# A change to a kernel

A Trainium2 kernel in raw Bass. Each change is traced through the code before it is run; then its result is given, and at the end why.

## The inputs

From the reference program:

~~~python
D_MODEL = 1024
BATCH = 1
SEQ = 512
DEPTH = 1
D_RNN = 1024
N_RNN_BLOCKS = 8
RNN_BLOCK = D_RNN // N_RNN_BLOCKS
CONV_WIDTH = 4
LRU_C = 8.0
HEAD_DIM = 64
N_Q_HEADS = 16
N_KV_HEADS = 4
Q_PER_KV = N_Q_HEADS // N_KV_HEADS
D_ATTN = N_Q_HEADS * HEAD_DIM
D_KV = N_KV_HEADS * HEAD_DIM
WINDOW = 128
BLOCK = 128
ROPE_DIM = HEAD_DIM // 4
ROPE_THETA = 500000.0
NORM_EPS = 1e-6
OFF_RNN_X = 0
OFF_RNN_G = OFF_RNN_X + D_RNN
OFF_Q = OFF_RNN_G + D_RNN
OFF_K = OFF_Q + D_ATTN
OFF_V = OFF_K + D_KV
OFF_ATTN_G = OFF_V + D_KV
OFF_MERGE_R = OFF_ATTN_G + D_ATTN
OFF_MERGE_A = OFF_MERGE_R + D_MODEL
D_IN = OFF_MERGE_A + D_MODEL
DEPTH_2 = 2
N_MIXERS = 2
N_HEADS = 16
GROUP = N_HEADS // N_KV_HEADS
IDX_HEADS = 8
IDX_DIM = 64
TOPK_MAX = 256
Q_BLOCK = 128
ROPE_THETA_2 = 10000.0
CONV_WIDTH_2 = 3
FFN_HIDDEN = int(math.ceil(8 * D_MODEL / 3 / 256) * 256)
N_A = (DEPTH_2 + 1) // 2
N_B = DEPTH_2 // 2
Q_COLS = N_HEADS * HEAD_DIM
K_COLS = N_KV_HEADS * HEAD_DIM
KI_COLS = IDX_DIM
def setup_inputs(seed=0):
    out = dict(first_inputs(seed))
    for name, value in second_inputs(seed + 1).items():
        if name != "x":
            out[name + "_2"] = value
    return out
def setup_inputs(seed=0):
    import zlib
    import numpy as np
    out = dict(_drawn_inputs(seed))
    spreads = {}
    factors = {'norm_g': 7.012,
     'conv_b': 3.225,
     'lru_b_a': 8.0,
     'lru_b_x': 8.0,
     'attn_sinks': 8.0,
     'norm1_g_2': 4.044,
     'norm2_g_2': 6.439,
     'attn_q_norm_g_2': 8.0,
     'attn_k_norm_g_2': 8.0,
     'idx_k_ln_g_2': 8.0,
     'idx_k_ln_b_2': 8.0}
    for name, (base, spread) in spreads.items():
        noise = np.random.default_rng([zlib.crc32(name.encode()), seed]).standard_normal(out[name].shape)
        drawn = base * np.exp(spread * noise) if base else spread * noise
        out[name] = __import__('jax').numpy.asarray(drawn.astype(out[name].dtype))
    for name, factor in factors.items():
        out[name] = (out[name] * factor).astype(out[name].dtype)
    return out
~~~

## The kernel

This version passes the check below. Parts that the changes do not touch are left out, as marked.

~~~python
from contextlib import ExitStack, contextmanager
import math
import numpy as np
import concourse.bass as bass
from concourse import mybir
F32 = mybir.dt.float32
F32R = mybir.dt.float32r
I32 = mybir.dt.int32
ACT = mybir.ActivationFunctionType
ALU = mybir.AluOpType
AXX = mybir.AxisListType.X
P = 128
S = 512
KC = 8
NB = S // P
BIG = KC * S
HD = 64
NKV = 4
TILE = KC * P
HALF = TILE // 2
# ... lines 21 to 46 left out
        at, n = CST[name]
# ... lines 48 to 64 left out
def first_rope_tables():
    half = 8
# ... lines 67 to 73 left out
def stream_plan():
# ... lines 75 to 77 left out
    ga, gr, mr = 28, 8, 36
    plan += [("w_in", ga), ("w_in", ga + 1)]
    for pair in FILL:
# ... lines 81 to 105 left out
FILL = [[("gr", 0), ("gr", 1)], [("gr", 2), ("gr", 3)], [("ga", 2), ("ga", 3)], [("gr", 4), ("gr", 5)],
# ... lines 107 to 112 left out
T_AO2 = T_QKV2 + 17
T_FFN0 = T_AO2 + 8
T_CONV = T_FFN0 + 2 * FFN_CHUNKS + 24
T_CONVB = T_CONV + 16
T_CO = T_CONVB + 8
T_FFN1 = T_CO + 8
# ... lines 119 to 124 left out
class Tile:
    def __init__(self, t0, i=0):
        self.t0, self.i = t0, i
        self.n = i * 4 + t0
        self.slot = t0 % 4
        self.turn = i + t0 // 4
        self.bank = t0 % 2
        self.uses = i * 2 + t0 // 2
    def next(self):
        return Tile(self.t0 + 1, self.i)
class Tally:
    def __init__(self, sem):
        self.sem, self.n = sem, 0
    def up(self, instruction, by=1):
# ... lines 139 to 156 left out
def build(nc, x, stream, ada, crow, lru_w, prm, cst, rope1, pos, out):
    with ExitStack() as ctx:
        base = (nc.sbuf_base + 31) // 32 * 32
        cursor = [base]
        def at(name, cols, where=None, dt=F32):
            if where is None:
                where = cursor[0]
                cursor[0] += (cols * 4 + 31) // 32 * 32
            return nc.alloc_sbuf_tensor_at(name, [P, cols], dt, offset=where)
        unit = [base + k * BIG * 4 for k in range(8)]
        cursor[0] = base + 8 * BIG * 4
        X = at("X", BIG, unit[0])
        H_hi = at("H_hi", BIG, unit[1], F32R)
        H_lo = at("H_lo", BIG, unit[2], F32R)
        U = at("U", BIG, unit[3])
        MG = at("MG", BIG, unit[3])
        MG_hi = at("MG_hi", BIG, unit[3], F32R)
        R = at("R", BIG, unit[4])
        YR_hi = at("YR_hi", BIG, unit[4], F32R)
        MG_lo = at("MG_lo", BIG, unit[4], F32R)
        Q = at("Q", BIG, unit[5])
        YA_hi = at("YA_hi", BIG, unit[5], F32R)
        I = at("I", BIG, unit[6])
# ... lines 180 to 192 left out
        A_hi = [at("A0_hi", BIG, unit[3], F32R), at("A1_hi", BIG, unit[5], F32R)]
# ... lines 194 to 198 left out
        W_hi = at("W_hi", 4 * HALF, dt=F32R)
        W_lo = at("W_lo", 4 * HALF, dt=F32R)
        KD = at("KD", NKV * S)
        V = at("V", NB * 2 * P)
        AW = at("AW", 4 * ADA_W)
        CROW = at("CROW", ADA_W)
        CS = at("CS", CST_COLS)
        PR = at("PR", PRM_COLS)
        MOD = at("MOD", 2 * 48)
# ... lines 208 to 213 stand in the diff
        PT1 = at("PT1", 2 * S, roped)
        sb1 = cursor[0]
        SB1 = at("SB1", 2 * 4 * 2 * P)
        KI = at("KI", S, sb1)
        WIS = at("WIS", S, sb1 + S * 4)
        WI = at("WI", NB * 8, sb1 + S * 8)
        XC = at("XC", S, sb1 + S * 12)
        SQ = at("SQ", 2 * S, unit[7] + S * 24)
# ... lines 222 to 224 left out
        SS = at("SS", S, unit[7] + S * 20)
# ... lines 226 to 232 left out
        G1 = at("G1", 2 * S)
        y2 = cursor[0]
        Y2 = at("Y2", 2 * S)
# ... lines 236 to 242 left out
        ps = [ctx.enter_context(nc.psum_tensor(f"bank{b}", [P, S], F32)) for b in range(8)]
        def sem(name):
            return ctx.enter_context(nc.semaphore(name))
# ... lines 246 to 251 left out
        hi_done, lo_done, used = sem("hi_done"), sem("lo_done"), sem("used")
        bank_free = [sem("bank_free0"), sem("bank_free1")]
# ... lines 254 to 256 left out
        prm_done = sem("prm_done")
        x_new, sq_done, ss_step = sem("x_new"), sem("sq_done"), sem("ss_step")
        var_done, root_done, rinv_done = sem("var_done"), sem("root_done"), sem("rinv_done")
        stat_mm, t1_done, h_hi_done, h_lo_done = sem("stat_mm"), sem("t1_done"), sem("h_hi_done"), sem("h_lo_done")
# ... lines 261 to 267 stand in the diff
        qraw, rot_mm, rope_done, v_done = sem("qraw"), sem("rot_mm"), sem("rope_done"), sem("v_done")
        x1_zero, half_in = sem("x1_zero"), [sem(f"half_in{k}") for k in range(3)]
        head_in, head_sq = sem("head_in"), sem("head_sq")
        ki_raw, ki_centred, ki_copy, ki_sq = sem("ki_raw"), sem("ki_centred"), sem("ki_copy"), sem("ki_sq")
# ... lines 272 to 280 left out
        fn_done, prod_done, a_hi_done, a_lo_done = sem("fn_done"), sem("prod_done"), sem("a_hi_done"), sem("a_lo_done")
# ... lines 282 to 294 left out
        def ch(t, j, n=S):
            return t[:, ds(j * S, n)]
        SPN = COL[:, 0:8]
        def gcol(layer, which, j):
            return COL[:, ds(j + (24 + 16 * layer + 8 * which), 1)]
        def mod(layer, m, j):
            return MOD[:, ds(j + (48 * layer + 8 * m), 1)]
# ... lines 302 to 314 left out
        def _(sp):
            def raw(tile, waits=True):
# ... lines 317 to 320 left out
            def ada_load(a_static, a, waits=True):
                if waits:
                    sp.wait_ge(ada_used, a - 3)
                slot = a_static % 4
# ... lines 325 to 382 left out
            for j in range(KC):
                sp.wait_ge(x_final, j + 1)
                sp.dma_start(out[:, j * S:(j + 1) * S], ch(X, j)).then_inc(out_done, 16)
            sp.wait_ge(out_done, 16 * KC)
        @block.tensor
        def _(pe):
            def linear(tile, hi, lo, chunks=KC, first=None, between=None, own=True):
                dst = ps[tile.bank][:]
                free = tile.uses if own else tile.uses - 1
                if not (isinstance(free, int) and free == 0):
                    pe.wait_ge(bank_free[tile.bank], free)
                for half in range(2):
                    sl = (2 * tile.slot + half) % 4
                    pe.wait_ge(lo_done, tile.n * 2 + (half + 1))
                    ks = range(4 * half, min(4 * half + 4, chunks))
                    for k in ks:
                        if first is not None:
                            pe.wait_ge(*first(k))
                        c = sl * HALF + (k % 4) * P
                        wh, wl = W_hi[:, c:c + P], W_lo[:, c:c + P]
                        pe.matmul(dst, wh, ch(hi, k), start=(k == 0), stop=False)
                        pe.matmul(dst, wh, ch(lo, k), start=False, stop=False)
                        mm = pe.matmul(dst, wl, ch(hi, k), start=False, stop=(k == chunks - 1))
                        if k == ks[-1]:
                            mm.then_inc(used, 1)
                        if between is not None:
                            between(k)
            def values(tile, between=None):
                nxt = tile.next()
                pe.wait_ge(bank_free[tile.bank], tile.uses)
                pe.wait_ge(bank_free[nxt.bank], nxt.uses)
                hi2, lo2 = (t[:, :].rearrange("p (t c) -> p t c", t=2) for t in (W_hi, W_lo))
                for k in range(KC):
                    if k % 4 == 0:
                        pe.wait_ge(lo_done, nxt.n * 2 + (k // 4 + 1))
                    c = (k // 4) * HALF + (k % 4) * P
                    wh, wl = hi2[:, :, c:c + P], lo2[:, :, c:c + P]
                    for n in range(NB):
                        dst = ps[n // 2][:, (n % 2) * 256:(n % 2 + 1) * 256].rearrange("p (t c) -> p t c", t=2)
                        hh, hl = (t[:, k * S + n * P:k * S + (n + 1) * P] for t in (H_hi, H_lo))
                        pe.matmul(dst, hh, wh, start=(k == 0 and n % 2 == 0), stop=False, skip_group_check=True)
                        pe.matmul(dst, hh, wl, start=False, stop=False, skip_group_check=True)
                        mm = pe.matmul(dst, hl, wh, start=False, stop=(k == KC - 1), skip_group_check=True)
                    if k % 4 == 3:
# ... lines 427 to 436 stand in the diff
                    pe.wait_ge(h_hi_done, 8 * idx + k + 1)
                    at = [((2 * tile.slot + k // 4) % 4) * HALF + (k % 4) * P for tile in (a, b)]
                    for dst, c in zip((ps[bank], ps[b.bank]), at):
                        pe.matmul(dst[:], W_hi[:, c:c + P], ch(H_hi, k), start=(k == 0), stop=False)
                        pe.matmul(dst[:], W_lo[:, c:c + P], ch(H_hi, k), start=False, stop=False)
                    pe.wait_ge(h_lo_done, 8 * idx + k + 1)
                    mm = pe.matmul(ps[bank][:], W_hi[:, at[0]:at[0] + P], ch(H_lo, k), start=False, stop=(k == 7))
                    if k % 4 == 3:
                        mm.then_inc(used, 1)
                    mm = pe.matmul(ps[b.bank][:], W_hi[:, at[1]:at[1] + P], ch(H_lo, k), start=False, stop=(k == 7))
                mm.then_inc(used, 2)
            def square_sums(z, parts, last, need=None):
                pe.wait_ge(*(need or ((sq_done, 8 * z + 8) if last else (ss_step, 8 * z + 8 - len(parts)))))
                for i, squares in enumerate(parts):
                    for n in range(NB):
                        c = 4 * i + n
                        mm = pe.matmul(ps[4][:, c:c + 1], squares[:, n * P:(n + 1) * P], cs("sel_all"),
                                       start=(c == 0 and not last), stop=(last and n == NB - 1), skip_group_check=True)
                if last:
                    mm.then_inc(stat_mm, 1)
            def stat_rows(at_col, bank):
                for n in range(NB):
                    mm = pe.transpose(ps[bank][:, n * P:(n + 1) * P],
                                      VC[:, at_col + n:at_col + n + 1].to_broadcast([P, P]), cs("ident"))
                return mm
            def busy(n, tile):
                if tile is None:
                    pe.wait_ge(ones_done, 1)
                    w, moving = MG_hi[:, 0:P], MG_hi[:, 0:S]
                else:
                    pe.wait_ge(lo_done, tile.n * 2 + 1)
                    at = 2 * tile.slot % 4 * HALF
                    w, moving = W_hi[:, at:at + P], W_hi[:, at:at + S]
                for _ in range(n):
                    pe.matmul(ps[7][:], w, moving, start=True, stop=True)
            def busy_heads(n):
                pe.wait_ge(lo_done, T_AO2 * 2 + 1)
                at = 2 * (T_AO2 % 4) % 4 * HALF
                for _ in range(n):
# ... lines 476 to 481 stand in the diff
                square_sums(z, (ch(SQ, 1),), True, need)
                busy(4, tile)
                pe.wait_ge(rinv_done, z + 1)
                stat_rows((z % 2) * 24 + 16, 2).then_inc(stat_mm, 1)
                busy(5, tile)
            def gates(i):
# ... lines 488 to 491 left out
                else:
                    pe.wait_ge(lru_in, 16)
                    pe.wait_ge(u_raw, 2)
                pe.matmul(ps[3][:], LW[:, j * P:(j + 1) * P], ch(U, j), start=True, stop=True)
                pe.matmul(ps[4][:], LW[:, (KC + j) * P:(KC + j + 1) * P], ch(U, j),
                          start=True, stop=True).then_inc(gate_mm, 1)
            def qk(s, heads=range(4)):
                g, n, keys = STEPS[s]
                w = len(keys) * P
                for h in heads:
                    m = 4 * (s - 16) + h
                    half, chunk = h % 2, 2 * g + h // 2
# ... lines 504 to 513 left out
                    mm = pe.matmul(dst, Q[rows, chunk * S + n * P:chunk * S + (n + 1) * P],
                                   KD[rows, k0:k0 + w],
                                   start=True, stop=True)
                    mm.then_inc(qk_mm, 1)
            def spread(s):
# ... lines 519 to 521 left out
                for h in range(4):
                    odd, c = h % 2, (s % 2) * 24 + 16 + h
                    mm = pe.matmul(ps[6][odd * HD:(odd + 1) * HD, (2 + h // 2) * P:(3 + h // 2) * P],
                                   SM[:, c:c + 1].to_broadcast([P, HD]), cs("ident"), start=True, stop=True)
                mm.then_inc(spread_mm, 1)
            def turn_probs(s):
# ... lines 528 to 539 left out
                for c in range(len(keys)):
# ... lines 541 to 544 left out
                    for h in range(4):
                        src = (s % 2) * 4 * width + h * w + c * P
                        to = (h % 2 * 2 + h // 2) * P
                        mm = pe.transpose(ps[banks[c]][:, to:to + P], SB[:, src:src + P], cs("ident"))
                    mm.then_inc(pt_mm, 1)
            def pv(s):
# ... lines 551 to 558 left out
                for c, kb in enumerate(keys):
# ... lines 560 to 564 left out
                    for odd in range(2):
                        mm = pe.matmul(ps[6][odd * HD:(odd + 1) * HD, 0:2 * P], V[:, at_col:at_col + HD],
# ... lines 567 to 569 left out
            def first_sums():
                pe.wait_ge(consts_in, 16)
                pe.wait_ge(ss_step, 7)
                for n in range(NB):
                    mm = pe.matmul(ps[4][:, n:n + 1], SS[:, n * P:(n + 1) * P], cs("sel_all"), start=True, stop=True)
                mm.then_inc(stat_mm, 1)
            def raw_chunk(tile, dst, k):
# ... lines 577 to 579 left out
                wh, wl = W_hi[:, c:c + P], W_lo[:, c:c + P]
# ... lines 581 to 584 left out
                mm = pe.matmul(dst[:], wh, ch(YR_lo, k), start=False, stop=(k == KC - 1))
# ... lines 586 to 665 left out
            def head_columns(squares, at_col, bank):
                for n in range(NB):
                    mm = pe.matmul(ps[bank][:, at_col + 2 * n:at_col + 2 * n + 2], squares[:, n * P:(n + 1) * P],
                                   cs("sel_head"), start=True, stop=True)
                return mm
            def head_rows(i):
                pe.wait_ge(krinv, i + 1)
                pe.wait_ge(krow_used, i)
                for n in range(NB):
                    for k in range(2):
                        c = 24 * i + 8 + 2 * n + k
                        mm = pe.matmul(ps[2][k * 64:(k + 1) * 64, n * P:(n + 1) * P],
# ... lines 678 to 683 left out
            def index(n, k):
# ... lines 685 to 692 left out
                for h in (2 * chunk, 2 * chunk + 1):
# ... lines 694 to 698 left out
                    mm = pe.matmul(ps[(5, 7)[h % 2]][:, at_col:at_col + w],
# ... lines 700 to 703 left out
            def in_qi1(k):
                if k == 3:
# ... lines 706 to 708 left out
                    for n in range(NB):
                        mm = pe.transpose(ps[5][:, n * 8:(n + 1) * 8], WIS[64:72, n * P:(n + 1) * P],
# ... lines 711 to 785 left out
            pe.wait_ge(bank_free[0], Tile(T_AO2 + T_AO2 % 2).uses)
            pe.wait_ge(bank_free[1], Tile(T_AO2 + 1 - T_AO2 % 2).uses)
# ... lines 788 to 805 left out
                    qk(s + 2)
            pv(31)
            pe.wait_ge(pt_out, PT_OUT(32))
            pe.wait_ge(pt_dve, 8)
# ... lines 810 to 822 stand in the diff
                else:
                    body(0, first)
                if sums is not None:
                    body(1, None, sums)
# ... lines 827 to 830 left out
            def ffn(t_first, layer, idx, pairs0):
                for kind, t0, bodies, _ in ffn_parts(t_first, layer):
                    if kind[0] == "gu":
                        segment(t0, bodies, H_hi, H_lo, pair=idx if kind[1] == 0 else None)
                    else:
                        g = kind[1]
                        need = pairs0 + sum(FFN_GROUPS[:g])
                        segment(t0, bodies, A_hi[g % 2], A_lo[g % 2], FFN_GROUPS[g],
                                first=lambda k, need=need: (a_lo_done, need + k + 1),
                                sums=4 if layer == 0 and g == 2 else None)
            ffn(T_FFN0, 0, 2, 16)
            norm_stat(4, Tile(T_CONV))
# ... lines 843 to 849 stand in the diff
            def split_hi(tile, halves=range(2), fn=ACT.Copy):
                act.wait_ge(raw_in[tile.slot], tile.turn * 16 + 16)
                for half in halves:
                    sl = (2 * tile.slot + half) % 4
                    if not (isinstance(tile.n, int) and 2 * tile.n + half < 4):
                        act.wait_ge(used, tile.n * 2 + (half - 3))
                    c = tile.slot * TILE + half * HALF
                    act.activation(W_hi[:, sl * HALF:(sl + 1) * HALF], RAW[:, c:c + HALF], fn).then_inc(hi_done, 1)
            def ready(tile):
                act.wait_ge(used, tile.n * 2 + 2)
            def square(k, c, source=X):
                if not (isinstance(c, int) and c < 2):
                    act.wait_ge(ss_step, c - 1)
                act.activation(ch(SQ, k % 2 if isinstance(k, int) else 0), ch(source, k), ACT.Square).then_inc(sq_done, 1)
            def root(z, w):
# ... lines 865 to 872 stand in the diff
                    if shift is None:
                        ins = act.copy(ch(H_hi, k), ch(G1, k % 2))
                    else:
                        ins = act.activation(ch(H_hi, k), ch(G1, k % 2), ACT.Identity, bias=shift(k))
                    ins.then_inc(h_hi_done, 1)
            def gate_fn(tile, fn, p, dst=None):
                ready(tile)
                if not (isinstance(p, int) and p < 2):
                    act.wait_ge(prod_done, p - 1)
                par = p % 2 if isinstance(p, int) else dst
                act.activation(ch(G1, par), ps[tile.bank][:], fn).then_inc(fn_done, 1)
            def product_hi(dst, p, par):
                act.wait_ge(prod_done, p + 1)
                act.copy(dst, ch(Y2, par)).then_inc(a_hi_done, 1)
# ... lines 887 to 889 left out
            act.activation(VK[:, 0:1], MG_hi[:, 0:1].bitcast(F32), ACT.Sqrt)
            split_hi(Tile(0))
            for k in range(KC):
                if k % 2 == 0:
                    act.wait_ge(x_in[k // 2], 16)
                act.activation(ch(YA_hi, k), ch(X, k), ACT.Copy, scale=pr("norm_g", k)).then_inc(raw_hi_done, 1)
                act.activation(ch(R, k), ch(X, k), ACT.Square).then_inc(sq_done, 1)
# ... lines 897 to 901 left out
            for k in range(KC):
# ... lines 903 to 907 left out
                act.copy(ch(H_hi, k), ch(G1, k % 2)).then_inc(h_hi_done, 1)
            act.copy(SS[:, :], ps[2][:]).then_inc(rows_out, 1)
            def gates_out(i):
                j = U_ORDER[i]
                act.wait_ge(gate_mm, i + 1)
                act.activation(ch(R, j), ps[3][:], ACT.Sigmoid, bias=pr("b_a", j)).then_inc(gate_out, 1)
                act.activation(ch(I, j), ps[4][:], ACT.Sigmoid, bias=pr("b_x", j)).then_inc(gate_out, 1)
            def u_out(t):
# ... lines 916 to 919 left out
                act.activation(ch(U, t), bank[:], ACT.Identity, scale=pr("conv_w", 24 + t),
                               bias=pr("conv_b", t)).then_inc(u_raw, 1)
# ... lines 922 to 981 left out
            def exps(s):
# ... lines 983 to 987 left out
                for h in range(4):
# ... lines 989 to 992 left out
                    else:
                        act.activation(SB[:, a:a + w], SB[:, a:a + w], ACT.Exp, bias=SM[:, m + 4 + h:m + 5 + h],
                                       scale=q_scale(n, 4 * g + h),
# ... lines 996 to 1024 left out
            def ga_out(t, j):
# ... lines 1026 to 1030 left out
                act.sem_inc(bank_free[t % 2], 1)
            ga_n = [0]
            act.wait_ge(crow_in, 16)
            act.activation(CROW[:], CROW[:], ACT.Silu).then_inc(crow_done, 1)
# ... lines 1035 to 1039 left out
            def fn_free(t):
                fn_count[0] += 1
                act.wait_ge(fn_done, fn_count[0])
                act.sem_inc(bank_free[t % 2], 1)
# ... lines 1044 to 1061 left out
            for s in range(16):
# ... lines 1063 to 1071 left out
                if s:
                    heads_hi(s - 1)
                    fill_hi(s - 1, 1)
                if s < 15:
# ... lines 1076 to 1097 stand in the diff
            with act.Fori(0, 4) as i:
                pair_body(T_MA, i, ACT.Sigmoid, 16, MG_hi, 16)
            for k in range(KC):
                split_hi(Tile(T_WO + k + 1))
# ... lines 1102 to 1105 left out
                act.activation(ch(SQ, 0), ch(X, k), ACT.Square).then_inc(sq_done, 1)
                act.wait_ge(ss_step, 8 + 2 * k)
                act.activation(ch(SQ, 1), ch(X, k), ACT.Square, scale=pr("final_g", k)).then_inc(sq_done, 1)
# ... lines 1109 to 1117 left out
            def index_keys_out():
                tile = Tile(T_QKV2)
                ready(tile)
                act.copy(ch(QR, 0), ps[PAIR_BANK][:]).then_inc(ki_raw, 1)
                act.mul(WIS[64:72, :], ps[PAIR_BANK][64:72, :], 8 ** -0.5 * HD ** -0.5).then_inc(wi_done, 1)
                act.wait_ge(ki_raw, 1)
                act.wait_ge(wi_done, 1)
                act.sem_inc(bank_free[tile.bank], 1)
            def index_keys_centred():
                act.wait_ge(ki_centred, 1)
                act.copy(XC[:, :], ps[2][:]).then_inc(ki_copy, 1)
                act.activation(ch(SQ, 0), ps[2][:], ACT.Square).then_inc(ki_sq, 1)
                act.wait_ge(wi_mm, 1)
                act.copy(WI[:, :], ps[5][:, 0:32]).then_inc(wi_done, 1)
# ... lines 1132 to 1198 left out
            for s in range(16, 32):
# ... lines 1200 to 1204 left out
                probs_out(s, (2,) if s == 27 else None)
                if s > 17:
                    heads_hi(s - 2)
                if s == 27:
# ... lines 1209 to 1230 stand in the diff
                    elif kind[1] < 2:
                        with act.Fori(0, bodies) as i:
                            for q in range(4):
                                split_hi(Tile(t0 + q + 1, i))
                    elif layer == 0:
                        residual_squares(t0, c0)
# ... lines 1237 to 1239 left out
            ffn(T_FFN0, 0, 24, 32)
            root(4, 1)
            norm_hi(3, lambda k: mod(1, 0, k), Tile(T_CONV + 2))
            pair_body(T_CONV, 0, ACT.Copy, 24 + 22, None, 24 + 22, True)
            with act.Fori(1, 4) as i:
                pair_body(T_CONV, i, ACT.Copy, 24 + 22, None, 24 + 22)
            with act.Fori(0, 2) as i:
# ... lines 1247 to 1262 stand in the diff
                    fnn += 2 * bodies
                elif kind[1] < 2:
                    with act.Fori(0, bodies) as i:
                        for q in range(4):
# ... lines 1267 to 1271 left out
        def _(pool):
            pool.memset(MG_hi[:, 0:S].bitcast(F32), 1.0).then_inc(ones_done, 1)
# ... lines 1274 to 1278 left out
            def low_half(tile, half):
                sl = (2 * tile.slot + half) % 4
                pool.wait_ge(hi_done, tile.n * 2 + (half + 1))
                c = tile.slot * TILE + half * HALF
                w = slice(sl * HALF, (sl + 1) * HALF)
                pool.tensor_tensor(W_lo[:, w], RAW[:, c:c + HALF], W_hi[:, w], ALU.subtract).then_inc(lo_done, 1)
            pool.wait_ge(lo_done, 6)
# ... lines 1286 to 1288 left out
            for j in range(KC):
                pool.wait_ge(gate_out, 2 * KC)
# ... lines 1291 to 1333 left out
            def y_region(t, s):
                g, n, _ = STEPS[s]
                return t[:, :].rearrange("p (k t) -> p k t", t=S)[:, 2 * g:2 * g + 2, n * P:(n + 1) * P]
            for s in range(16, 31):
# ... lines 1338 to 1343 stand in the diff
            def link(ins):
                chain.up(ins)
                dve.wait_ge(dve_chain, chain.n)
            def split_lo(tile, halves=range(2)):
                for half in halves:
                    sl = (2 * tile.slot + half) % 4
                    dve.wait_ge(hi_done, tile.n * 2 + (half + 1))
                    c = tile.slot * TILE + half * HALF
                    w = slice(sl * HALF, (sl + 1) * HALF)
                    dve.tensor_tensor(W_lo[:, w], RAW[:, c:c + HALF], W_hi[:, w], ALU.subtract).then_inc(lo_done, 1)
            def ready(tile):
                dve.wait_ge(used, tile.n * 2 + 2)
# ... lines 1356 to 1379 left out
            def variance(z, w):
                dve.wait_ge(stat_mm, STAT_COLS(z))
                dve.sem_inc(ss_step, 1)
                a = (z % 2) * 24
                dve.tensor_scalar(VC[:, a:a + 4 * w], ps[4][:, 0:4 * w], EPS, None, ALU.add).then_inc(var_done, 1)
            def inverse(z, w):
                dve.wait_ge(root_done, z + 1)
                a = (z % 2) * 24
                v, r, t = VC[:, a:a + 4 * w], VC[:, a + 16:a + 16 + 4 * w], VC[:, a + 8:a + 8 + 4 * w]
                link(dve.reciprocal(r, t))
                link(dve.tensor_tensor(t, v, r, ALU.mult))
                link(dve.scalar_tensor_tensor(out=t, in0=t, scalar=-0.5, in1=r, op0=ALU.mult, op1=ALU.mult))
                dve.scalar_tensor_tensor(out=r, in0=t, scalar=1.5, in1=r, op0=ALU.add, op1=ALU.mult).then_inc(rinv_done, 1)
            def inv_rms(z):
                variance(z, 1)
                inverse(z, 1)
                dve.wait_ge(stat_mm, STAT_ROWS(z))
            def norm_lo(idx, gain, shift=None, third=None):
                def lo(k):
                    dve.wait_ge(h_hi_done, 8 * idx + k + 1)
                    if shift is None:
                        ins = dve.tensor_tensor(ch(H_lo, k), ch(G1, k % 2), ch(H_hi, k), ALU.subtract)
                    else:
                        ins = dve.scalar_tensor_tensor(out=ch(H_lo, k), in0=ch(G1, k % 2), scalar=shift(k),
                                                       in1=ch(H_hi, k), op0=ALU.add, op1=ALU.subtract)
                    ins.then_inc(h_lo_done, 1)
                for k in range(KC):
                    if k >= 2:
                        dve.wait_ge(h_lo_done, 8 * idx + k - 1)
                    dve.scalar_tensor_tensor(out=ch(G1, k % 2), in0=ch(X, k), scalar=gain(k), in1=ps[2][:],
                                             op0=ALU.mult, op1=ALU.mult).then_inc(t1_done, 1)
                    if k:
                        lo(k - 1)
                lo(KC - 1)
                if third is not None:
                    split_lo(third, (0,))
# ... lines 1416 to 1901 left out
            def score(s, h):
# ... lines 1903 to 1909 left out
                dve.tensor_tensor_reduce(out=SB2[:, a:a + w], in0=ps[QK_BANK(s, h)][:, 0:w], in1=BIAS[:, n * S:n * S + w],
                                         scale=1.0, scalar=-3e38, op0=ALU.add, op1=ALU.max,
# ... lines 1912 to 1951 left out
                        query_roots(2)
                    minus_max(s + 2)
            y_scaled(31)
# ... lines 1955 to 1966 stand in the diff
                    dve.wait_ge(x_new, c0 - 8 + k + 1)
# ... lines 1968 to 1985 stand in the diff
                        jj = i * 2 + h
# ... lines 1987 to 1995 stand in the diff
                                          ALU.subtract).then_inc(a_lo_done, 1)
                    if with_ada:
                        ada_step(q, i + r)
            def ffn(t_first, layer, p0, f0, y0, c0):
                r = ADA_COLS // 4
                for kind, t0, bodies, with_ada in ffn_parts(t_first, layer):
                    if kind[0] == "gu":
                        if kind[1] == 0:
                            swiglu_body(t0, 0, p0, f0, y0, 0, with_ada, r, True)
                        with dve.Fori(1 if kind[1] == 0 else 0, bodies) as i:
                            swiglu_body(t0, i, p0, f0, y0, kind[1], with_ada, r)
                        p0 += 2 * bodies
                        f0 += 2 * bodies
                        y0 += 2 * bodies
                    elif kind[1] < 2:
                        with looped(dve, bodies, chain, 4) as i:
                            for q in range(4):
# ... lines 2013 to 2019 left out
                                dve.sem_inc(bank_free[tile.bank], 1)
# ... lines 2021 to 2024 left out
                    else:
                        for k in range(KC):
# ... lines 2027 to 2030 left out
                            dve.scalar_tensor_tensor(out=ch(X, k), in0=ps[tile.bank][:], scalar=mod(layer, 5, k),
                                                     in1=ch(X, k), op0=ALU.mult, op1=ALU.add).then_inc(x_final, 1)
                            if k < 6:
                                dve.wait_ge(x_final, k + 1)
                                dve.sem_inc(bank_free[tile.bank], 1)
# ... lines 2036 to 2041 left out
            def conv_body(i, behind_norm=False):
                for q in range(4):
# ... lines 2044 to 2048 left out
                    if q % 2:
                        h = q // 2
                        par = h % 2
                        ready(tile)
                        dve.wait_ge(fn_done, i * 2 + (46 + h + 1))
                        z = ch(Y2, par)
                        link(dve.tensor_tensor(z, ps[tile.bank][:], ch(G1, par), ALU.mult))
                        dve.sem_inc(bank_free[tile.bank], 1)
# ... lines 2057 to 2067 left out
                        ins.then_inc(prod_done, 1)
                        dve.wait_ge(prod_done, i * 2 + (46 + h + 1))
# ... lines 2070 to 2072 left out
            with dve.Fori(0, 2) as i:
                for q in range(4):
                    tile = Tile(T_CONVB + q, i)
                    split_lo(tile.next())
                    ready(tile)
                    par = q % 2
                    j = i * 4 + q
                    dve.wait_ge(a_lo_done, i * 4 + (16 + 22 + q))
                    dve.tensor_tensor(ch(Y2, par), ps[tile.bank][:], ch(ZC, j), ALU.mult).then_inc(prod_done, 1)
# ... lines 2082 to 2090 stand in the diff
for _bits in (6, 12):
    _unit = 2.0 ** -_bits if not TWO_PI_PARTS else 2.0 ** -17
    _part = math.floor(_rest / _unit) * _unit
    TWO_PI_PARTS.append(_part)
# ... lines 2095 to 2098 left out
PAIR_BANK = 3
# ... lines 2100 to 2106 left out
def KD_AT(head, half):
    return (head // 2 + (0 if head % 2 == half else 2)) * S
# ... lines 2109 to 2114 left out
def STAT_ROWS(z):
    return 2 * z + 2
# ... lines 2117 to 2123 left out
def column_tiles(w):
    rows, cols = w.shape
# ... lines 2126 to 2140 left out
    for layer in range(2):
# ... lines 2142 to 2154 left out
        at, n = PRM[name]
# ... lines 2156 to 2188 left out
~~~

## The check

Each version is built for the chip and then run in the instruction-level simulator with its race detector on. The run must end, and the outputs must be finite and agree with the reference within bounds. A version can fail by a data race, a semaphore race, a deadlock, NaN or inf, wrong values, a read of memory that it has not written, or a refusal by the build. The simulator fills memory that was never written with NaN and refuses most reads of bytes that still belong to an earlier tile.

## Change 1, to the kernel above

~~~diff
--- before.py
+++ after.py
@@ -208,6 +208,9 @@
         MODR = at("MODR", 2 * 48)
         MODQ = at("MODQ", 4)
         COL = at("COL", 96)
+        put_hi, put_lo = (None, MG_hi, H_hi), (None, MG_lo, H_lo)
+        SH = at("SH", 16, None, F32R)
+        RB = at("RB", 4)
         SM = at("SM", 64)
         roped = cursor[0]
         ROPE = at("ROPE", 2 * S)
@@ -261,7 +264,8 @@
         x_final = sem("x_final")
         ones_done = sem("ones_done")
         raw_hi_done, raw_lo_done = sem("raw_hi_done"), sem("raw_lo_done")
-        rows_out, u_raw = sem("rows_out"), sem("u_raw")
+        rows_out, u_raw, raw_out = sem("rows_out"), sem("u_raw"), sem("raw_out")
+        shift_cols, shift_mm = sem("shift_cols"), sem("shift_mm")
         u_done, gate_mm, gate_out = sem("u_done"), sem("gate_mm"), sem("gate_out")
         b2_done, root_b = sem("b2_done"), sem("root_b")
         ta_done, iu_done, states_done = sem("ta_done"), sem("iu_done"), sem("states_done")
@@ -427,10 +431,10 @@
                         mm.then_inc(used, 1 if k == 3 else 3)
                     if between is not None:
                         between(k)
-            def linear_pair(t0, idx, bank=PAIR_BANK):
+            def linear_pair(t0, idx, bank=PAIR_BANK, own=True):
                 a, b = Tile(t0), Tile(t0 + 1)
                 if b.uses:
-                    pe.wait_ge(bank_free[b.bank], b.uses)
+                    pe.wait_ge(bank_free[b.bank], b.uses if own else b.uses - 1)
                 for k in range(KC):
                     if k % 4 == 0:
                         pe.wait_ge(lo_done, b.n * 2 + k // 4 + 1)
@@ -476,6 +480,33 @@
                     pe.matmul(ps[4][:, 2 * P:4 * P], W_hi[:, at:at + P], W_hi[:, at:at + 2 * P], start=True, stop=True)
             def early_sums(z):
                 return lambda k: square_sums(z, (SS,), False) if k == 5 else None
+            def put_off_chunk(tile, r, k):
+                if k % 4 == 0:
+                    pe.wait_ge(lo_done, tile.n * 2 + k // 4 + 1)
+                c = ((2 * tile.slot + k // 4) % 4) * HALF + (k % 4) * P
+                wh, wl = W_hi[:, c:c + P], W_lo[:, c:c + P]
+                pe.wait_ge(raw_hi_done, 8 * r + k + 1)
+                pe.matmul(ps[5][:], wh, ch(put_hi[r], k), start=(k == 0), stop=False)
+                pe.matmul(ps[5][:], wl, ch(put_hi[r], k), start=False, stop=False)
+                pe.matmul(ps[6][:, 0:2], wh, SH[:, 2 * k:2 * k + 2], start=(k == 0), stop=False)
+                mm = pe.matmul(ps[6][:, 0:2], wl, SH[:, 2 * k:2 * k + 2], start=False, stop=(k == KC - 1))
+                if k == KC - 1:
+                    mm.then_inc(shift_mm, 1)
+                pe.wait_ge(raw_lo_done, 8 * r + k + 1)
+                mm = pe.matmul(ps[5][:], wh, ch(put_lo[r], k), start=False, stop=(k == KC - 1))
+                if k % 4 == 3:
+                    mm.then_inc(used, 1)
+            def put_off(z, tile, r):
+                pe.wait_ge(shift_cols, r)
+                for k in range(3):
+                    put_off_chunk(tile, r, k)
+                square_sums(z, (ch(SQ, 1),), True)
+                for k in range(3, 6):
+                    put_off_chunk(tile, r, k)
+                pe.wait_ge(rinv_done, z + 1)
+                stat_rows((z % 2) * 24 + 16, 2).then_inc(stat_mm, 1)
+                for k in range(6, KC):
+                    put_off_chunk(tile, r, k)
             def norm_stat(z, tile, need=None):
                 if tile is not None:
                     busy(5, tile)
@@ -810,13 +841,16 @@
             for q in range(8):
                 linear(Tile(T_AO2 + q), YA_hi, YA2_lo, first=(lambda k: (y_lo_done, 29 + k // 2 if k < 4 else 32)) if q == 0 else None,
                        between=early_sums(3) if q == 7 else None)
-            norm_stat(3, Tile(T_FFN0))
+            put_off(3, Tile(T_FFN0), 1)
             def segment(t0, bodies, hi, lo, chunks=KC, first=None, pair=None, sums=None):
                 def body(i, f, s=None):
                     for q in range(4):
                         linear(Tile(t0 + q, i), hi, lo, chunks, first=f if q == 0 else None,
                                between=early_sums(s) if q == 3 and s is not None else None)
-                if pair is not None:
+                if pair in (2, 4):
+                    linear_pair(t0 + 1, pair, own=False)
+                    linear(Tile(t0 + 3), hi, lo, own=False)
+                elif pair is not None:
                     linear_pair(t0, pair)
                     linear(Tile(t0 + 2), hi, lo, own=False)
                     linear(Tile(t0 + 3), hi, lo)
@@ -843,7 +877,7 @@
             segment(T_CONV, 4, H_hi, H_lo, pair=3)
             segment(T_CONVB, 2, H_hi, H_lo)
             segment(T_CO, 2, B_hi, B_lo, first=lambda k: (a_lo_done, 16 + 22 + k + 1), sums=5)
-            norm_stat(5, Tile(T_FFN1))
+            put_off(5, Tile(T_FFN1), 2)
             ffn(T_FFN1, 1, 4, 16 + 22 + 8)
         @block.scalar
         def _(act):
@@ -865,8 +899,15 @@
                 act.wait_ge(var_done, z + 1)
                 a = (z % 2) * 24
                 act.activation(VC[:, a + 8:a + 8 + 4 * w], VC[:, a:a + 4 * w], ACT.Sqrt).then_inc(root_done, 1)
-            def norm_hi(idx, shift=None, third=None):
+            def norm_hi(idx, shift=None, third=None, raw=None):
                 for k in range(KC):
+                    if raw is not None and k == 0:
+                        split_hi(Tile(raw + 2), (0,), ACT.Identity)
+                        ready(Tile(raw))
+                    if raw is not None and k == 1:
+                        split_hi(Tile(raw + 2), (1,), ACT.Identity)
+                    if raw is not None and k == 6:
+                        split_hi(Tile(raw + 3), (0,), ACT.Identity)
                     if k == 7 and third is not None:
                         split_hi(third, (0,), ACT.Identity)
                     act.wait_ge(t1_done, 8 * idx + k + 1)
@@ -1076,22 +1117,29 @@
                     fill_gate(s, 0)
                     fill_hi(s, 0)
             heads_hi(15)
-            def pair_body(t0, i, fn, p0, dst_hi, b0, behind_norm=False):
+            def pair_body(t0, i, fn, p0, dst_hi, b0, behind_norm=False, raw=0):
                 for q in range(2):
                     ga, gb = Tile(t0 + 2 * q, i), Tile(t0 + 2 * q + 1, i)
                     pn = i * 2 + (p0 + q)
                     par = (p0 + q) % 2
                     first = behind_norm and q == 0
-                    if first:
+                    if first and raw:
+                        split_hi(Tile(t0 + 3), (1,))
+                    elif first:
                         split_hi(gb.next(), (1,))
                     elif not behind_norm:
                         split_hi(ga.next())
                     ready(ga)
                     act.wait_ge(prod_done, pn - 1)
-                    act.activation(ch(G1, par), ps[PAIR_BANK if first else ga.bank][:], fn).then_inc(fn_done, 1)
+                    if first and raw:
+                        act.wait_ge(raw_out, raw)
+                        act.activation(ch(G1, par), ch(Y2, 1 - par), fn, bias=RB[:, 2:3]).then_inc(fn_done, 1)
+                    else:
+                        act.activation(ch(G1, par), ps[PAIR_BANK if first else ga.bank][:], fn).then_inc(fn_done, 1)
                     act.wait_ge(fn_done, i * 2 + (b0 + q + 1))
                     act.sem_inc(bank_free[ga.bank], 1)
-                    split_hi(gb.next().next() if first else gb.next())
+                    if not (first and raw):
+                        split_hi(gb.next().next() if first else gb.next())
                     if dst_hi is not None:
                         product_hi(ch(dst_hi, i * 2 + q), pn, par)
             assert p[0] == 16 and fn_count[0] == 16
@@ -1209,22 +1257,25 @@
                     exps(s + 1)
             heads_hi(30)
             heads_hi(31)
-            def residual_squares(t0, c0):
+            def residual_squares(t0, c0, gain=None, r=0):
                 for k in range(KC):
                     split_hi(Tile(t0 + k + 1))
                     if k == 7:
                         split_hi(Tile(t0 + 9))
                     act.wait_ge(x_new, c0 - 8 + k + 1)
                     square(k, c0 + k)
-            residual_squares(T_AO2, 24)
+                    if gain is not None:
+                        act.activation(ch(put_hi[r], k), ch(X, k), ACT.Copy, scale=gain(k)).then_inc(raw_hi_done, 1)
+            residual_squares(T_AO2, 24, lambda k: gcol(0, 1, k), 1)
             root(3, 1)
-            norm_hi(2, lambda k: mod(0, 3, k), Tile(T_FFN0 + 2))
+            norm_hi(2, lambda k: mod(0, 3, k), None, T_FFN0)
+            act.copy(SS[:, :], ps[2][:]).then_inc(rows_out, 1)
             def ffn(t_first, layer, pairs0, c0):
                 pn = pairs0
                 for kind, t0, bodies, _ in ffn_parts(t_first, layer):
                     if kind[0] == "gu":
                         if kind[1] == 0:
-                            pair_body(t0, 0, ACT.Silu, pn, A_hi[0], pn, True)
+                            pair_body(t0, 0, ACT.Silu, pn, A_hi[0], pn, True, 1)
                         with act.Fori(1 if kind[1] == 0 else 0, bodies) as i:
                             pair_body(t0, i, ACT.Silu, pn, A_hi[kind[1] % 2], pn)
                         pn += 2 * bodies
@@ -1247,16 +1298,17 @@
                 for q in range(4):
                     split_hi(Tile(T_CONVB + q + 1, i))
                     product_hi(ch(B_hi, i * 4 + q), i * 4 + (24 + 22 + 8 + q), q % 2)
-            residual_squares(T_CO, 40)
+            residual_squares(T_CO, 40, lambda k: gcol(1, 1, k), 2)
             root(5, 1)
-            norm_hi(4, lambda k: mod(1, 3, k), Tile(T_FFN1 + 2))
+            norm_hi(4, lambda k: mod(1, 3, k), None, T_FFN1)
+            act.copy(SS[:, :], ps[2][:]).then_inc(rows_out, 1)
             ffn2_p = 24 + 22 + 8 + 8
             pn = ffn2_p
             fnn = 24 + 22 + 8
             for kind, t0, bodies, _ in ffn_parts(T_FFN1, 1):
                 if kind[0] == "gu":
                     if kind[1] == 0:
-                        pair_body(t0, 0, ACT.Silu, pn, A_hi[0], fnn, True)
+                        pair_body(t0, 0, ACT.Silu, pn, A_hi[0], fnn, True, 2)
                     with act.Fori(1 if kind[1] == 0 else 0, bodies) as i:
                         pair_body(t0, i, ACT.Silu, pn, A_hi[kind[1] % 2], fnn)
                     pn += 2 * bodies
@@ -1338,6 +1390,11 @@
                 pool.wait_ge(y_hi_done, s + 1)
                 heads = YT2[:, (s % 2) * 2 * P:(s % 2 + 1) * 2 * P].rearrange("p (k t) -> p k t", k=2)
                 pool.tensor_tensor(y_region(YA2_lo, s), heads, y_region(YA_hi, s), ALU.subtract).then_inc(y_lo_done, 1)
+            for t0 in (T_FFN0, T_FFN1):
+                pool.wait_ge(lo_done, 2 * (t0 + 2))
+                for t in (t0 + 2, t0 + 3):
+                    for half in range(2):
+                        low_half(Tile(t), half)
         @block.vector
         def _(dve):
             chain = Tally(dve_chain)
@@ -1955,12 +2012,35 @@
             dve.wait_ge(y_hi_done, 32)
             dve.tensor_tensor(y_region(YA2_lo, 31), YT2[:, 2 * P:4 * P].rearrange("p (k t) -> p k t", k=2),
                               y_region(YA_hi, 31), ALU.subtract).then_inc(y_lo_done, 1)
-            def residual(t0, c0, layer, m, x0):
+            def put_off_shift(layer, m):
+                cols = MOD[:, 48 * layer + 8 * m:48 * layer + 8 * m + 8]
+                sh = SH[:, :].rearrange("p (k two) -> p two k", two=2)
+                link(dve.tensor_copy(sh[:, 0], cols))
+                dve.tensor_tensor(sh[:, 1], cols, sh[:, 0], ALU.subtract).then_inc(shift_cols, 1)
+            def put_off_rms(z, t0):
+                variance(z, 1)
+                inverse(z, 1)
+                split_lo(Tile(t0 + 1), (1,))
+                dve.wait_ge(stat_mm, STAT_ROWS(z))
+            def put_off_out(t0, r):
+                dve.wait_ge(shift_mm, r)
+                link(dve.tensor_copy(RB[:, 0:2], ps[6][:, 0:2]))
+                link(dve.tensor_tensor(RB[:, 2:3], RB[:, 0:1], RB[:, 1:2], ALU.add))
+                dve.wait_ge(rows_out, r + 1)
+                ready(Tile(t0))
+                dve.tensor_tensor(ch(Y2, 1), ps[5][:], SS[:, :], ALU.mult).then_inc(raw_out, 1)
+            def residual(t0, c0, layer, m, x0, r=0, gain=None):
+                def low(k):
+                    dve.wait_ge(raw_hi_done, 8 * r + k + 1)
+                    dve.scalar_tensor_tensor(out=ch(put_lo[r], k), in0=ch(X, k), scalar=gain(k), in1=ch(put_hi[r], k),
+                                             op0=ALU.mult, op1=ALU.subtract).then_inc(raw_lo_done, 1)
                 for k in range(KC):
                     tile = Tile(t0 + k)
                     split_lo(tile.next())
                     if k == 7:
                         split_lo(Tile(t0 + 9), (0,))
+                    if gain is not None and k:
+                        low(k - 1)
                     ready(tile)
                     dve.scalar_tensor_tensor(out=ch(X, k), in0=ps[tile.bank][:], scalar=mod(layer, m, k),
                                              in1=ch(X, k), op0=ALU.mult, op1=ALU.add).then_inc(x_new, 1)
@@ -1968,18 +2048,22 @@
                     dve.sem_inc(bank_free[tile.bank], 1)
                     if k < 7:
                         sum_square(c0 + k, k == 0)
+                    elif gain is not None:
+                        low(7)
                     else:
                         split_lo(Tile(t0 + 9), (1,))
-            residual(T_AO2, 24, 0, 2, 0)
-            inv_rms(3)
-            norm_lo(2, lambda k: gcol(0, 1, k), lambda k: mod(0, 3, k), Tile(T_FFN0 + 2))
+            put_off_shift(0, 3)
+            residual(T_AO2, 24, 0, 2, 0, 1, lambda k: gcol(0, 1, k))
+            put_off_rms(3, T_FFN0)
+            norm_lo(2, lambda k: gcol(0, 1, k), lambda k: mod(0, 3, k))
+            put_off_out(T_FFN0, 1)
             def swiglu_body(t0, i, p0, f0, y0, g, with_ada, r, behind_norm=False):
                 for q in range(4):
                     tile = Tile(t0 + q, i)
+                    if behind_norm and q == 3:
+                        dve.wait_ge(lo_done, 2 * (t0 + 4))
                     if not behind_norm or q == 3:
                         split_lo(tile.next())
-                    elif q == 0:
-                        split_lo(Tile(t0 + 2), (1,))
                     if q % 2:
                         h = q // 2
                         par = (p0 + h) % 2
@@ -1987,9 +2071,8 @@
                         ready(tile)
                         dve.wait_ge(fn_done, i * 2 + (f0 + h + 1))
                         dve.wait_ge(a_lo_done, i * 2 + (y0 + h))
-                        dve.tensor_tensor(ch(Y2, par), ps[tile.bank][:], ch(G1, par), ALU.mult).then_inc(prod_done, 1)
-                        if behind_norm and q == 1:
-                            split_lo(Tile(t0 + 3))
+                        gated = ps[PAIR_BANK if behind_norm and q == 1 else tile.bank]
+                        dve.tensor_tensor(ch(Y2, par), gated[:], ch(G1, par), ALU.mult).then_inc(prod_done, 1)
                         dve.wait_ge(a_hi_done, i * 2 + (y0 + h + 1))
                         dve.sem_inc(bank_free[tile.bank], 1)
                         dve.tensor_tensor(ch(A_lo[g % 2], jj), ch(Y2, par), ch(A_hi[g % 2], jj),
@@ -2082,9 +2165,12 @@
                     dve.wait_ge(a_hi_done, i * 4 + (16 + 22 + q + 1))
                     dve.sem_inc(bank_free[tile.bank], 1)
                     dve.tensor_tensor(ch(B_lo, j), ch(Y2, par), ch(B_hi, j), ALU.subtract).then_inc(a_lo_done, 1)
-            residual(T_CO, 40, 1, 2, 0)
-            inv_rms(5)
-            norm_lo(4, lambda k: gcol(1, 1, k), lambda k: mod(1, 3, k), Tile(T_FFN1 + 2))
+            dve.wait_ge(shift_mm, 1)
+            put_off_shift(1, 3)
+            residual(T_CO, 40, 1, 2, 0, 2, lambda k: gcol(1, 1, k))
+            put_off_rms(5, T_FFN1)
+            norm_lo(4, lambda k: gcol(1, 1, k), lambda k: mod(1, 3, k))
+            put_off_out(T_FFN1, 2)
             ffn(T_FFN1, 1, 62, 54, 46, 0)
 TWO_PI_PARTS = []
 _rest = 2 * math.pi
~~~

### Trace

1. Hunks in order.
- Allocation: `SH` ([P,16] F32R), `RB` ([P,4]), and the aliases `put_hi`/`put_lo` (`MG_hi`/`MG_lo` for r=1, `H_hi`/`H_lo` for r=2).
- Semaphores: `raw_out`, `shift_cols`, `shift_mm`.
- `linear_pair`: gains `own`.
- PE: `put_off_chunk` and `put_off` write ps[5], ps[6][:,0:2], ps[4] and ps[2].
- PE: `put_off` replaces `norm_stat` for z=3 and z=5; pairs 2 and 4 start at t0+1.
- ACT: `norm_hi` splits t0+2 and half of t0+3; `pair_body` reads `Y2` chunk 1 with bias `RB`; `residual_squares` writes `put_hi`; a copy of ps[2] to `SS` raises `rows_out`.
- Pool: low halves of t0+2 and t0+3.
- DVE: `put_off_shift`, `put_off_rms`, `put_off_out`, `low(k)` in `residual`, and changed splits and gated bank in `swiglu_body`.

2. Algebra. H is X·gain·rinv + shift, so W·H is rinv·W·(gain·X) + W·shift. ps[5] holds the raw product, `SS` the rinv rows copied from ps[2], and `RB[:,2:3]` the shift product. `put_off_out` forms ps[5]·SS, and ACT applies Silu with that bias. `SH` has hi in even columns and the remainder in odd ones: `"p (k two) -> p two k"`, so sh[:,0] is step 2, count 8. `SH[:, 2*k:2*k+2]` is then the pair for k, and the sum of the two result columns is right. The gains are the same `gcol(layer,1,k)` and the shifts are m=3 both before and after.

3. Weight halves, with T_FFN0 = n. `residual_squares` splits n (as T_AO2+8) and n+1 in full. `norm_hi` k=0 splits n+2 half 0, which needs used ≥ 2n+1: `put_off_chunk` k=3 raises it to that. `ready(Tile(raw))` and half 1 need 2n+2, raised at k=7. At k=6, n+3 half 0 needs 2n+3, raised by the pair at its k=3. That matmul needs H chunks 0..3, which are finished by then, so no circle forms. n+3 half 1 in `pair_body` needs 2n+4, raised at the pair's k=7 by tile n+1's last matmul. That slot held n+1 half 1, so the overwrite is safe. n+4 half 0 needs 2n+5, met by the final `mm.then_inc(used, 2)`.

4. lo_done order. DVE writes n and n+1 half 0 in `residual`, then n+1 half 1 in `put_off_rms`, giving 2n+4. Pool waits `2 * (t0 + 2)` = 2n+4 and then adds four. DVE waits `2 * (t0 + 4)` before n+4. Is there a point where two engines could raise the count unordered? None: each hand-over is a wait on the exact total. PE's pair needs b.n*2+1 = 2n+5, Pool's first increment, whose hi_done comes from ACT at k=0. Pool's writes to `W_lo` follow hi_done, which ACT raised only after its `used` wait, so PE's reads of the old half are over.

5. Could `residual` lock up? DVE at k=1 runs `low(0)`, needing raw_hi_done 8r+1, from ACT trip 0 after square 0. At k=4, `low(3)` needs ACT trip 3, whose square waits ss_step c0+2, already raised by `sum_square(c0+1)`. At k=7, `low(6)` needs trip 6 only. ACT trip 7 first splits t0+9, needing T_AO2+7 consumed. PE's k=5 there waits ss_step 31, raised by DVE at trip 6. Then `low(7)` needs ACT's trip 7, whose square waits c0+6. Everything advances.

6. `put_off` on PE: `shift_cols` r is raised before `residual`; chunks 0..2 need raw counts; then sq_done 8z+8; chunks 3..5; rinv_done; rows; chunks 6 and 7. DVE's `put_off_rms` comes after all eight lows, so no low that a chunk needs waits on the normalisation. The remaining H writes wait for `ready(Tile(raw))`.

7. H reuse for r=2. PE reads `H_hi` as `put_hi` while `norm_hi` is about to write it. The `ready` at k=0 waits until the last matmul on T_FFN1, and DVE's `H_lo` write waits h_hi_done after that. The raw writes themselves follow x_new, which follows T_CO tile 0, behind T_CONVB on PE; the skill's TensorE page states matmuls complete in program order. Nothing is overwritten early.

8. `MG_hi`/`MG_lo` for r=1. `A_hi[0]` shares unit 3, but it is written in `product_hi` after prod_done, past used 2n+2. The homes of `YA2_lo` and of the second attention's buffers are in left-out lines 180–198, so overlap with units 3 and 4 during T_AO2 cannot be decided here.

9. `G1` as gate destination. ACT writes G1 chunk 0 in `pair_body`, while DVE's `lo(6)` reads it. `ready(ga)` is now T_FFN0's count and no longer implies the lows are complete. The preceding `split_hi(Tile(t0 + 3), (1,))` waits used 2n+4, though, and PE raised that after h_lo_done 8·idx+8. That line orders the pair.

10. `Y2` and `RB`. pn is 16, then 62, both even, so `1 - par` is 1, the chunk `put_off_out` writes. `RB` is linked before the raw_out instruction. DVE writes Y2 chunk 1 again at q=3 after waiting fn_done f0+2, later than ACT's read.

11. PSUM. ps[5] and ps[6] are separate banks, each opened by one start at k=0; ps[4] keeps the `early_sums` start, with nothing else starting there in between. ps[6] is read after shift_mm, following its last write. ps[5] is read after used 2n+2. ACT's read of ps[2] for `SS` follows t1_done 8·idx+8, DVE's last read of it; so the skill's PSUM collision rule is kept. For r=2, PE's return to banks 5 and 6 is behind raw_out and fn_done.

12. Bank credits. T_FFN0 skips its own bank, so b = t0+2 waits uses−1, the count through T_AO2+6. t0+1 goes to bank 3, so t0+3 also waits uses−1. ACT and DVE still give one credit per tile, hence t0+4 and t0+5 wait full counts truthfully. DVE reads `ps[PAIR_BANK]` for q=1 after used 2n+4, tile n+1 complete, while b works in another bank.

13. `rows_out`: 1 from the first norm, then 2 and 3, matching `r + 1`. raw_hi_done starts at 8; raw_lo_done's first eight are in left-out lines. `SH` is rewritten for layer 1 after shift_mm 1. MOD m=3 has no visible writer between `put_off_shift` and the old read place. Operands: F32R outputs from ACT and DVE, per-partition gains, 2-column matmuls; none contradicts the Trainium skill. Growth is 96 bytes.

14. Weighing: no printed line yields a fault. The riskiest new access is ACT's write of G1 chunk 0, closed by the 2n+4 wait inside `split_hi(Tile(t0 + 3), (1,))`. The residual risk is a hidden overlap of units 3 and 4 with `YA2_lo`, which would give a race or wrong values. The forecast is a pass.

Verdict before the run: it passes the check (chance of passing: 77 in 100).

### Result

The version passed the check.

## Why change 1 passed

A near version failed with a semaphore race:

~~~text
SemaphoreRace: DVE (I-14665) increments semaphore 119:lo_done from 210 to 211 and is not ordered after PE (I-5209)'s wait for it >= 209, which can be met by Pool (I-12165) (incremented it to 209) and also by this update: on hardware the wait may pass after either.
~~~

From that version to this one:

~~~diff
--- before.py
+++ after.py
@@ -2061,4 +2061,6 @@
                 for q in range(4):
                     tile = Tile(t0 + q, i)
+                    if behind_norm and q == 3:
+                        dve.wait_ge(lo_done, 2 * (t0 + 4))
                     if not behind_norm or q == 3:
                         split_lo(tile.next())
~~~

The place where the near version breaks is `lo_done`, a count that PE trusts and that two engines raise. With n the first feed-forward tile, DVE ends at 2n+4, Pool adds 2n+5 to 2n+8 for tiles n+2 and n+3, and DVE resumes at 2n+9 for n+4.

The near version has no wait between Pool's last increment and DVE's next. Its message fits n = 101, an inference since the tile constants are not all printed. There PE's wait for 209 is 2n+7, the first half of tile n+3 in `linear(Tile(t0 + 3), hi, lo, own=False)`, and DVE's step from 210 to 211 is 2n+9.

ACT's split of n+4 half 0 needs only `used` 2n+5, which the pair passes (2n+6) before PE reaches that wait. So DVE could raise the count while Pool still writes n+3's low half.

`dve.wait_ge(lo_done, 2 * (t0 + 4))` holds DVE until 2n+8 = 210, so Pool's increment alone has met 209 first. The rule is the message's: one wait must not be met by different unordered increments. On a chip the early pass would let PE read an unfinished `W_lo`; that is not run.

The trace in hindsight. The forecast was right. Step 4 decided it: Pool takes 2n+5 to 2n+8 and "DVE waits `2 * (t0 + 4)` before n+4" is its content, recounted as correct. One number is false: step 10 says that pn is 16 for the first feed-forward, but `ffn(T_FFN0, 0, 24, 32)` passes 24 (16 belongs to `T_MA`); 24 is even too, so its conclusion that `1 - par` is 1 stands. Step 14 ranked the `G1` write as riskiest; the near run shows the `lo_done` hand-over breaking when its wait is absent. Step 5's `ss_step` counts rest on the left-out `sum_square`, step 8 on left-out lines 180–198, and step 13 on left-out `raw_lo_done` increments. The pass settles step 8's open overlap for the simulator only.

To carry over. When increments of one counting semaphore move between engines, check at each hand-over, in both directions, that no consumer wait can be met by different unordered increments, for example because the resuming engine waits for the other's full total or is ordered after every consumer wait that counts the other's increments. Being ordered behind some of the consumer's earlier work, here the pair's `used`, does not order it behind the consumer's later wait.
